# A change to a kernel

A Trainium2 kernel in Tile. Each change is traced through the code before it is run; then its result is given, and at the end why.

## The inputs

From the reference program:

~~~python
D_MODEL = 1024
BATCH = 1
SEQ = 1024
DEPTH = 2
GRID_W = 64
CTX_LEN = 256
EPS = 1e-6
ROPE_BASE = 10000.0
CONV_CH = 256
CONV_K = 31
RET_HEADS = 4
RET_DK = 64
RET_DV = 64
RET_CHUNK = 64
MLA_HEADS = 8
MLA_Q_RANK = 256
MLA_KV_RANK = 128
MLA_NOPE = 64
MLA_ROPE = 32
MLA_V = 64
D_MIX = CONV_CH + RET_HEADS * RET_DV + MLA_HEADS * MLA_V
PROJ_SIZES = (2 * CONV_CH, RET_HEADS * RET_DK, RET_HEADS * RET_DK, RET_HEADS * RET_DV, RET_HEADS * RET_DV,
              MLA_Q_RANK, MLA_KV_RANK, MLA_ROPE)
D_IN = 2 * CONV_CH + 2 * RET_HEADS * RET_DK + 2 * RET_HEADS * RET_DV + MLA_Q_RANK + MLA_KV_RANK + MLA_ROPE
D_FF = ((8 * D_MODEL // 3 + 255) // 256) * 256
ATTN_BLOCK = 128
kernel_name = "hybrid_conv_retention_mla_dit_block"
_drawn_inputs = setup_inputs
def setup_inputs(seed: int = 0) -> dict:
    key = jax.random.key(seed)
    ks = iter(jax.random.split(key, 32))
    L = DEPTH
    def nrm(shape, scale):
        return jax.random.normal(next(ks), shape, jnp.float32) * scale
    def gain(n):
        return 1.0 + nrm((L, n), 0.02)
    base = jnp.log1p(-jnp.power(2.0, -5.0 - jnp.arange(RET_HEADS, dtype=jnp.float32)))
    return {
        "x": nrm((BATCH, SEQ, D_MODEL), 1.0),
        "c": nrm((BATCH, D_MODEL), 1.0),
        "ctx": nrm((BATCH, CTX_LEN, D_MODEL), 1.0),
        "c_ctx": nrm((D_MODEL,), 1.0),
        "mod_w": nrm((L, D_MODEL, 6 * D_MODEL), 0.5 * D_MODEL ** -0.5),
        "mod_b": nrm((L, 6 * D_MODEL), 0.02),
        "pre1_g": gain(D_MODEL),
        "post1_g": gain(D_MODEL),
        "pre2_g": gain(D_MODEL),
        "post2_g": gain(D_MODEL),
        "w_in": nrm((L, D_MODEL, D_IN), D_MODEL ** -0.5),
        "conv_w": nrm((L, CONV_K, CONV_CH), CONV_K ** -0.5),
        "conv_b": nrm((L, CONV_CH), 0.02),
        "conv_ln_g": gain(CONV_CH),
        "conv_ln_b": nrm((L, CONV_CH), 0.02),
        "ret_log_decay": base[None, None, :] * jnp.exp(nrm((L, 2, RET_HEADS), 0.1)),
        "ret_gn_g": gain(RET_HEADS * RET_DV),
        "mla_q_norm_g": gain(MLA_Q_RANK),
        "mla_w_uq": nrm((L, MLA_Q_RANK, MLA_HEADS * (MLA_NOPE + MLA_ROPE)), MLA_Q_RANK ** -0.5),
        "mla_kv_norm_g": gain(MLA_KV_RANK),
        "mla_w_ukv": nrm((L, MLA_KV_RANK, MLA_HEADS * (MLA_NOPE + MLA_V)), MLA_KV_RANK ** -0.5),
        "w_out": nrm((L, D_MIX, D_MODEL), D_MIX ** -0.5),
        "ffn_w_in": nrm((L, D_MODEL, 2 * D_FF), D_MODEL ** -0.5),
        "ffn_w_out": nrm((L, D_FF, D_MODEL), D_FF ** -0.5),
    }
def setup_inputs(seed=0):
    import zlib
    import numpy as np
    out = dict(_drawn_inputs(seed))
    spreads = {}
    factors = {'pre1_g': 4.381,
     'post1_g': 6.546,
     'pre2_g': 5.027,
     'post2_g': 6.865,
     'conv_b': 5.706,
     'conv_ln_g': 35.566,
     'conv_ln_b': 36.165,
     'ret_gn_g': 8.0,
     'mla_q_norm_g': 8.0,
     'mla_kv_norm_g': 8.0}
    for name, (base, spread) in spreads.items():
        noise = np.random.default_rng([zlib.crc32(name.encode()), seed]).standard_normal(out[name].shape)
        drawn = base * np.exp(spread * noise) if base else spread * noise
        out[name] = __import__('jax').numpy.asarray(drawn.astype(out[name].dtype))
    for name, factor in factors.items():
        out[name] = (out[name] * factor).astype(out[name].dtype)
    return out
~~~

## The kernel

This version passes the check below. Parts that the changes do not touch are left out, as marked.

~~~python
import math
from contextlib import ExitStack
import numpy as np
import concourse.bass as bass
import concourse.tile as tile
from concourse import mybir
from concourse.masks import make_identity
F32 = mybir.dt.float32
F32R = mybir.dt.float32r
BF16 = mybir.dt.bfloat16
AF = mybir.ActivationFunctionType
ALU = mybir.AluOpType
AX = mybir.AxisListType
PSUM = bass.MemoryType.PSUM
DRAM = bass.MemoryType.DRAM
D = 1024
T = 1024
TC = 256
L = 2
# ... lines 20 to 24 left out
H_MLA = 8
NOPE = 64
ROPE = 32
DQ = NOPE + ROPE
FF = 2816
NJ = FF // 128
KT = D // 128
LAT = list(range(8))
CTX = [8, 9]
NTOK = T + TC
SCALE = DQ ** -0.5
NV = 89 + 48
def body(tc, I, out):
    nc = tc.nc
    mult, add, sub = ALU.mult, ALU.add, ALU.subtract
    def pool(name, bufs=1, space=None, side=None):
        kw = {}
        if space is not None:
            kw["space"] = space
        if side is not None:
            kw["side"] = side
        return tc.tile_pool(name=name, bufs=bufs, reuse_waits="tile", **kw)
    es = ExitStack()
    cp = es.enter_context(pool("const"))
    rawp = es.enter_context(pool("raw", 3))
    whp = es.enter_context(pool("wh", 4))
    wlp = es.enter_context(pool("wl", 4))
    smp = es.enter_context(pool("small", 4))
    drp = es.enter_context(tc.tile_pool(name="dram", bufs=1, space=DRAM))
    pst = [None]
    pools = {}
    def psum(**tags):
        if pst[0] is not None:
            pst[0].close()
        pst[0] = ExitStack()
        pools.clear()
        for tag, bufs in tags.items():
            pools[tag] = pst[0].enter_context(pool(f"ps_{tag}", bufs, PSUM))
    def bank(tag="mm", cols=512):
        return pools[tag].tile([128, cols], F32, name=tag, tag=tag)
    def tt(out, a, b, op, eng=None):
        (eng or nc.vector).tensor_tensor(out=out, in0=a, in1=b, op=op)
    def split(h, l, t, heng=None, leng=None):
        if heng is None:
            nc.scalar.copy(h, t)
        else:
            heng.tensor_copy(h, t)
        tt(l, t, h, sub, leng)
    def piece(src, n=1024, heng=None, leng=None):
        raw = rawp.tile([128, 1024], F32, name="raw", tag="raw")
        nc.sync.dma_start(out=raw[:, :n], in_=src)
        h = whp.tile([128, 1024], F32R, name="wh", tag="wh")
        l = wlp.tile([128, 1024], F32R, name="wl", tag="wl")
        split(h[:, :n], l[:, :n], raw[:, :n], heng, leng or nc.gpsimd)
        return h, l
    def mms(ps, xs, start=True, stop=True):
        for i, (a, b) in enumerate(xs):
            nc.tensor.matmul(ps, lhsT=a, rhs=b, start=start and i == 0, stop=stop and i == len(xs) - 1)
    class Ticks:
        def __init__(self):
            self.n, self.q = 0, []
        def later(self, d, f, *a):
            self.q.append((self.n + d, len(self.q), f, a))
        def run(self, until):
            while True:
                due = sorted(x[:2] for x in self.q if x[0] <= until)
                if not due:
                    return
                i = next(i for i, x in enumerate(self.q) if x[:2] == due[0])
                _, _, f, a = self.q.pop(i)
                f(*a)
        def tick(self):
            self.n += 1
            self.run(self.n)
# ... lines 99 to 104 stand in the diff
    cin = cp.tile([128, KT, 2], F32, name="cin")
    nc.sync.dma_start(out=cin, in_=I["cond"])
    vec = cp.tile([128, L, NV], F32, name="vec")
    O_PRE, O_CW, O_CB, O_LG, O_LB, O_GN, O_QN, O_KN, O_MB = (0, 8), 16, 78, 80, 82, 84, 86, 88, 89
    mh = cp.tile([128, 1], F32, name="mh")
    nc.vector.memset(mh, -0.5)
    ones = cp.tile([128, 2], F32, name="ones")
    nc.vector.memset(ones, 1.0)
    fold = cp.tile([5, 2], F32, name="fold")
    posd = cp.tile([128, 2, 128], F32, name="posd")
    posc = cp.tile([128, 4], F32, name="posc")
    cw = cp.tile([128, L, 2 * KW], F32, name="cw")
    cs = cp.tile([128, KT, 2], F32, name="cs")
    nc.scalar.activation(out=cs, in_=cin, func=AF.Tanh, scale=0.5)
    nc.vector.scalar_tensor_tensor(out=cs, in0=cs, scalar=1.0, in1=cin, op0=add, op1=mult)
    nc.vector.tensor_scalar_mul(cs, cs, 0.5)
    cst = cp.tile([128, KT, 2, 2], F32R, name="cst")
    nc.vector.tensor_copy(cst[:, :, :, 0], cs)
    tt(cst[:, :, :, 1], cs, cst[:, :, :, 0], sub)
    dT, xi, zeta, gC = [], [], [], []
    def load_consts():
        nc.sync.dma_start(out=vec, in_=I["vecs"].rearrange("l p n -> p l n"))
        nc.sync.dma_start(out=fold, in_=I["fold"])
    def decay_tables():
        nc.sync.dma_start(out=posd, in_=I["posd"])
        nc.sync.dma_start(out=posc, in_=I["posc"])
        nc.vector.tensor_scalar_mul(cw, vec[:, :, O_CW:O_CW + 2 * KW], 0.5)
        for l in range(L):
            lg = cp.tile([128, 2, H_RET], F32, name=f"lg{l}")
            nc.sync.dma_start(out=lg, in_=I["decay"][l:l + 1, :].to_broadcast([128, 2 * H_RET]))
            d = cp.tile([128, H_RET, 128], F32, name=f"dT{l}")
            for h in range(H_RET):
                nc.vector.tensor_scalar(out=d[:, h, :], in0=posd[:, 1, :], scalar1=lg[:, 1, h:h + 1], scalar2=None, op0=mult)
                nc.vector.scalar_tensor_tensor(out=d[:, h, :], in0=posd[:, 0, :], scalar=lg[:, 0, h:h + 1], in1=d[:, h, :],
                                               op0=mult, op1=add)
            nc.scalar.activation(out=d, in_=d, func=AF.Exp)
# ... lines 141 to 143 left out
            for i in range(2):
                nc.scalar.activation(out=x_[:, i, :], in_=lg[:, i, :], func=AF.Exp, scale=posc[:, i:i + 1])
                nc.scalar.activation(out=z_[:, i, :], in_=lg[:, i, :], func=AF.Exp, scale=posc[:, 2 + i:3 + i])
                nc.scalar.activation(out=g_[64 * i:64 * i + 64, :], in_=lg[64 * i:64 * i + 64, i, :], func=AF.Exp, scale=128.0)
            dT.append(d), xi.append(x_), zeta.append(z_), gC.append(g_)
    def rstd_of(ss, n, w=1):
        v = smp.tile([128, 4], F32, name="rv", tag="rv")
        nc.vector.tensor_scalar(out=v[:, :w], in0=ss, scalar1=1.0 / n, scalar2=EPS, op0=mult, op1=add)
        r = smp.tile([128, 4], F32, name="rr", tag="rr")
        tt(r[:, :w], v[:, :w], mh.to_broadcast([128, w]), ALU.pow, nc.gpsimd)
        return r
    modA, modS, modG = {}, {}, {}
    def mod_mm(l, s, mp, rp, tag, leng):
        rows = mp.tile([5, 1024], F32, name="rows", tag="rows")
        nc.sync.dma_start(out=rows[4:5, :], in_=I["mod_b"][l, s:s + 1, :])
        ps = [bank(tag) for _ in range(2)]
        for k in range(KT):
            raw = rp.tile([128, 1024], F32, name="raw", tag="raw")
            nc.sync.dma_start(out=raw, in_=I["mod_w"][l, k * 128:k * 128 + 128, s * D:s * D + D])
            h = whp.tile([128, 1024], F32R, name="wh", tag="wh")
            w = wlp.tile([128, 1024], F32R, name="wl", tag="wl")
            split(h, w, raw, None, leng)
            c4 = cst[:, k].rearrange("p a b -> p (a b)")
            for hf in range(2):
                c = slice(hf * 512, hf * 512 + 512)
                mms(ps[hf][:4], [(c4, h[:, c]), (c4, w[:, c])], k == 0, k == KT - 1)
        for hf in range(2):
            nc.scalar.copy(rows[0:4, hf * 512:hf * 512 + 512], ps[hf][:4])
# ... lines 172 to 198 left out
    def mod_vec(l, s, ws, mp, tag):
        accs = {w: mp.tile([128, 1024], F32, name=f"macc{w}", tag=f"macc{w}") for w in ws}
        for k in range(KT):
            raw = rawp.tile([128, 1024], F32, name="raw", tag="raw")
# ... lines 203 to 243 left out
    class Feat:
        def __init__(self, p, tag):
            self.h, self.l = [], []
            for g, n in enumerate((512, 512, 256)):
                self.h.append(p.tile([128, KT, n], F32R, name=f"{tag}h{g}"))
                self.l.append(p.tile([128, KT, n], F32R, name=f"{tag}l{g}"))
# ... lines 250 to 263 left out
    def modulate_pair(feat, tp, xns, tiles, A, S, tag, raw=None):
        w = 1 if tiles[0] >= 8 else 0
        g, o = tiles[0] // 4, (tiles[0] % 4) * 128
        for k0 in range(0, KT, 2):
# ... lines 268 to 278 left out
            for k in range(2):
                nc.scalar.activation(out=t[:, k], in_=pv[:, k], func=AF.Identity, scale=A[:, k0 + k, w:w + 1],
                                     bias=S[:, k0 + k, w:w + 1])
# ... lines 282 to 285 left out
    for t in CTX:
        xcur[t] = I["ctx"][0, (t - 8) * 128:(t - 8) * 128 + 128, :]
# ... lines 288 to 293 left out
    def postnorm(x, ys, us, G, dst, xeng):
        ss = smp.tile([128, 2], F32, name="ss2", tag="ss2")
        junk = smp.tile([128, 512], BF16, name="junk", tag="junk", bufs=1)
        for i, y in enumerate(ys):
            nc.scalar.activation(out=junk, in_=y, func=AF.Square, accum_out=ss[:, i:i + 1])
        s1 = smp.tile([128, 1], F32, name="s1", tag="s1")
        tt(s1, ss[:, 0:1], ss[:, 1:2], add)
        r = rstd_of(s1, D)
        for i in range(2):
            c = slice(i * 512, i * 512 + 512)
            nc.vector.scalar_tensor_tensor(out=us[i], in0=ys[i], scalar=r[:, :1], in1=G[:, c], op0=mult, op1=mult)
            tt(x[:, c], x[:, c], us[i], add, xeng)
        nc.scalar.dma_start(out=dst, in_=x)
    def new_x(l, i, t):
        if l == L - 1 and i == 1:
            return out[0, t * 128:t * 128 + 128, :]
        d = drp.tile([128, D], F32, name=f"xs{l}{i}{t}")
# ... lines 311 to 316 left out
    GR = [(0, 512), (512, 512), (1024, 256)]
    psum(mm=2, tr=4, aux=2)
    featp = ExitStack()
    feat = Feat(featp.enter_context(pool("hT0", side="right")), "f0")
    front = ExitStack()
    tp = front.enter_context(pool("pre0", 2))
    with ExitStack() as st:
        tp1 = st.enter_context(pool("pre1"))
        rp = st.enter_context(pool("praw", 5))
        raw0 = tp1.tile([128, KT, 512], F32, name="raw0")
        def norm_tile(t):
            x = load_x(tp, t)
            xn = tp.tile([128, D], F32, name="xn", tag="xn", bufs=4)
# ... lines 330 to 332 left out
            modulate_pair(None, tp, [norm_tile(a), norm_tile(a + 1)], (a, a + 1), None, None, "tr", raw0)
        load_consts()
        for s in (1, 0):
            mod_mm(0, s, tp1, rp, "mm", nc.vector)
        A, S = modA[0, 0], modS[0, 0]
        for k in range(KT):
            t = tp.tile([128, 512], F32, name="ht", tag="ht")
            nc.scalar.activation(out=t, in_=raw0[:, k], func=AF.Identity, scale=A[:, k, 0:1], bias=S[:, k, 0:1])
            split(feat.h[0][:, k], feat.l[0][:, k], t, nc.vector, nc.vector)
    def front_pair(a):
        xns = [norm_tile(a), norm_tile(a + 1)]
        tk.later(6, modulate_pair, feat, tp, xns, (a, a + 1), A, S, "aux")
    for i, a in enumerate((4, 6, 8)):
        tk.later(6 * i, front_pair, a)
    for l in range(L):
        last = l == L - 1
        tiles = LAT if last else LAT + CTX
        kvt = LAT + CTX
        groups = GR[:2] if last else GR
        V = vec[:, l]
# ... lines 353 to 359 stand in the diff
        AW = CW - 30
        y0 = cvp.tile([128, 2, CW], F32, name=f"cy{l}")
        offs = [15, 15 + 512, 15 + T + 15]
        for ct in range(2):
            nc.vector.memset(y0[:, ct, 0:15], 0.0)
            nc.vector.memset(y0[:, ct, 15 + T:30 + T], 0.0)
            if not last:
                nc.vector.memset(y0[:, ct, CW - 15:CW], 0.0)
        apcs = [[piece(I["w_a"][l, ct, kh]) for kh in range(2)] for ct in range(2)]
        tk.tick()
        for g, (o, n) in enumerate(groups):
            for ct in range(2):
                pp = [bank("mm") for _ in range(2)]
                for hf in range(2):
                    for k in range(KT):
                        wh, wl = apcs[ct][k // 4]
                        c = (k % 4) * 256 + hf * 128
                        xh, xl = feat.grp(k, g)
                        mms(pp[hf][:, :n], [(wh[:, c:c + 128], xh), (wh[:, c:c + 128], xl), (wl[:, c:c + 128], xh)],
                            k == 0, k == KT - 1)
                        if k % 2:
                            tk.tick()
                th = cvp.tile([128, 512], F32, name="th", tag="th")
                nc.scalar.activation(out=th[:, :n], in_=pp[1][:, :n], func=AF.Tanh, scale=0.5)
                nc.vector.scalar_tensor_tensor(out=y0[:, ct, offs[g]:offs[g] + n], in0=th[:, :n], scalar=1.0,
                                               in1=pp[0][:, :n], op0=add, op1=mult)
        if l == 0:
            tk.flush()
            decay_tables()
        tk.flush()
        front.close()
        acc = cvs.enter_context(pool(f"cacc{l}", side="right")).tile([128, 2, AW], F32, name=f"cacc{l}")
        rtp = rts.enter_context(pool(f"ret{l}"))
        ST = rtp.tile([128, 10, 256], F32, name=f"ST{l}")
        sp = sts.enter_context(pool(f"stage{l}", 2))
        nc.vector.memset(ST[:, 0, :], 0.0)
        def conv_taps():
            for ct in range(2):
                for j in range(KW):
                    w = cw[:, l, ct * KW + j:ct * KW + j + 1]
                    if j == 0:
                        nc.vector.tensor_scalar(out=acc[:, ct, :], in0=y0[:, ct, 0:AW], scalar1=w,
                                                scalar2=V[:, O_CB + ct:O_CB + ct + 1], op0=mult, op1=add)
                    else:
                        nc.vector.scalar_tensor_tensor(out=acc[:, ct, :], in0=y0[:, ct, j:j + AW], scalar=w, in1=acc[:, ct, :],
                                                       op0=mult, op1=add)
                    yield
        taps = conv_taps()
        def load_chunk(name, ncol):
            return [piece(I[name][l, kp], 2 * ncol) for kp in range(4)]
        def project(pcs, ncol, t):
            ps = bank("mm")
            for k in range(KT):
                wh, wl = pcs[k // 2]
                c = slice((k % 2) * ncol, (k % 2) * ncol + ncol)
                xh, xl = feat.tok(k, t)
                mms(ps[:, :ncol], [(xh, wh[:, c]), (xl, wh[:, c]), (xh, wl[:, c])], k == 0, k == KT - 1)
                if k % 2:
                    tk.tick()
            return ps
        def rope_tm(p, dst, tab, nh, f):
            w = 4 * f
            n = nh * w
            m1 = p.tile([128, 256], F32, name="m1", tag="m1", bufs=1)
            m2 = p.tile([128, 256], F32, name="m2", tag="m2", bufs=1)
            tt(m1[:, :n].rearrange("p (h w) -> p h w", h=nh), dst.rearrange("p (h w) -> p h w", h=nh),
               tab[:, 0:1, :].to_broadcast([128, nh, w]), mult, nc.gpsimd)
# ... lines 427 to 512 left out
        def ret_values(t, q, kv, qxT, stt, AT):
            po = bank("aux")
# ... lines 515 to 532 left out
        def ret_store(t, z):
            pt = bank("aux")
# ... lines 535 to 537 left out
            for i in range(2):
                nc.scalar.activation(out=m[:, i, :], in_=pt[:, i * 128:i * 128 + 128], func=AF.Copy,
                                     scale=V[:, O_GN + i:O_GN + i + 1])
# ... lines 541 to 544 left out
        pcs = load_chunk("w_kv", 512)
# ... lines 546 to 548 left out
        pcs = load_chunk("w_qg", 512)
# ... lines 550 to 553 left out
        pcs = load_chunk("w_c", 416)
# ... lines 555 to 558 left out
        cT = [cts.enter_context(pool(f"cT{l}{x}")).tile([128, 3, NTOK], F32R, name=f"cT{l}{x}") for x in "hl"]
        sts = ExitStack()
        sc = sts.enter_context(pool(f"stagec{l}", 2))
        krd = drp.tile([32, NTOK], F32, name=f"krd{l}")
        def evac_cq(t, ps):
            ss = smp.tile([128, 2], F32, name="ss2", tag="ss2")
            cq = sc.tile([128, 416], F32, name="cq", tag="cq", bufs=3)
            nc.scalar.copy(cq, ps[:, :416])
            junk = sc.tile([128, 256], F32, name="junk", tag="junk")
            nc.scalar.activation(out=junk, in_=cq[:, :256], func=AF.Square, scale=2.0 ** -0.5, accum_out=ss[:, 0:1])
            nc.scalar.activation(out=junk[:, :128], in_=cq[:, 256:384], func=AF.Square, accum_out=ss[:, 1:2])
# ... lines 570 to 572 left out
            if t < 8:
                tab = sc.tile([128, 2, 32], F32, name="rkr", tag="rkr")
                nc.sync.dma_start(out=tab, in_=I["rope_kr"][t])
                rope_tm(sc, cq[:, 384:], tab, 1, 8)
            tk.later(4, cq_transposes, t, cq)
        def cq_transposes(t, cq):
            pt = bank("aux")
            for i in range(4):
                w = 128 if i < 3 else 32
                nc.tensor.transpose(pt[:w, i * 128:i * 128 + 128], cq[:, i * 128:i * 128 + w], ident)
            ct = sc.tile([128, 4, 128], F32, name="ct", tag="ct")
            for i in range(3):
                nc.scalar.activation(out=ct[:, i, :], in_=pt[:, i * 128:i * 128 + 128], func=AF.Copy,
                                     scale=V[:, O_QN + i:O_QN + i + 1])
            nc.scalar.copy(ct[:32, 3, :], pt[:32, 384:512])
            c = slice(t * 128, t * 128 + 128)
            split(cT[0][:, :, c], cT[1][:, :, c], ct[:, :3, :], nc.vector, nc.vector)
            nc.sync.dma_start(out=krd[:, c], in_=ct[:32, 3, :])
        def conv_norm(t):
            c = t * 128 if t < 8 else (t * 128 + 15)
            ps = bank("ry")
            for i in range(2):
                nc.tensor.transpose(ps[:, i * 128:i * 128 + 128], acc[:, i, c:c + 128], ident)
# ... lines 596 to 601 left out
            nc.vector.tensor_scalar(out=z, in0=ps[:, :256], scalar1=mv[:, 0:1], scalar2=r[:, :1], op0=sub, op1=mult)
            tk.later(4, conv_store, t, z)
        def conv_store(t, z):
            pt = bank("rx")
            for i in range(2):
                nc.tensor.transpose(pt[:, i * 128:i * 128 + 128], z[:, i * 128:i * 128 + 128], ident)
            w = sc.tile([128, 2, 128], F32, name="cwv", tag="cwv")
            for i in range(2):
                nc.scalar.activation(out=w[:, i, :], in_=pt[:, i * 128:i * 128 + 128], func=AF.Identity,
                                     scale=V[:, O_LG + i:O_LG + i + 1], bias=V[:, O_LB + i:O_LB + i + 1])
            th = sc.tile([128, 2, 128], F32, name="cth", tag="cth")
            nc.scalar.activation(out=th, in_=w, func=AF.Tanh, scale=0.5)
            nc.vector.tensor_scalar(out=th, in0=th, scalar1=0.5, scalar2=0.5, op0=mult, op1=add)
            tt(w, w, th, mult, nc.gpsimd)
            nc.sync.dma_start(out=mix[t][:, 0:2, :], in_=w)
        for t, ps in first:
            evac_cq(t, ps)
        for i, t in enumerate(kvt[2:]):
            for j in range(2):
                if 2 * i + j < len(tiles):
                    tk.later(1 + 2 * j, conv_norm, tiles[2 * i + j])
            evac_cq(t, project(pcs, 416, t))
        tk.flush()
# ... lines 625 to 651 stand in the diff
        nc.sync.dma_start(out=rtab, in_=I["rope_q"])
        pp2 = prs.enter_context(pool(f"prep{l}", 3, side="right"))
        kd = [drp.tile([128, NTOK], F32, name=f"kd{l}{i}") for i in range(4)]
        qd = [drp.tile([DQ, NTOK], F32, name=f"qd{l}{i}") for i in range(H_MLA)]
        wh, wl = piece(I["w_ukv"][l])
        for o, n in GR:
            for pr in range(4):
                ps = bank("mm")
                c = slice(pr * 128, pr * 128 + 128)
                xh, xl = cT[0][:, 2, o:o + n], cT[1][:, 2, o:o + n]
                mms(ps[:, :n], [(wh[:, c], xh), (wh[:, c], xl), (wl[:, c], xh)])
                t = pp2.tile([128, 512], F32, name="kt", tag="kt")
                nc.vector.tensor_copy(t[:, :n], ps[:, :n])
                nc.sync.dma_start(out=kd[pr][:, o:o + n], in_=t[:, :n])
        wq = [piece(I["w_uq"][l, k]) for k in range(2)]
        def qproj(ps, ci, o, n):
            c = slice(ci * 128, ci * 128 + 128)
            for k in range(2):
                xh, xl = cT[0][:, k, o:o + n], cT[1][:, k, o:o + n]
                mms(ps, [(wq[k][0][:, c], xh), (wq[k][0][:, c], xl), (wq[k][1][:, c], xh)], k == 0, k == 1)
        def q_nope(pr):
            for o, n in groups:
                ps = bank("mm")
                qproj(ps[:, :n], pr, o, n)
                t = pp2.tile([128, 512], F32, name="qt", tag="qt")
                nc.scalar.copy(t[:, :n], ps[:, :n])
                for i in range(2):
                    nc.sync.dma_start(out=qd[2 * pr + i][0:NOPE, o:o + n], in_=t[i * 64:i * 64 + 64, :n])
        def q_rope(qu):
            for o, n in groups:
                ps = bank("mm")
                qproj(ps[:, :n], 4 + qu, o, n)
                t = pp2.tile([128, 512], F32, name="qr", tag="qr")
                if o < T:
                    ps2 = bank("mm")
                    qproj(ps2[:, :n], 6 + qu, o, n)
                    t2 = pp2.tile([128, 512], F32, name="qr2", tag="qr2")
                    tt(t[:, :n], ps[:, :n], rtab[:, 0, o:o + n], mult)
                    tt(t2[:, :n], ps2[:, :n], rtab[:, 1, o:o + n], mult)
                    tt(t[:, :n], t[:, :n], t2[:, :n], add, nc.gpsimd)
                else:
                    nc.vector.tensor_copy(t[:, :n], ps[:, :n])
                for i in range(4):
                    nc.sync.dma_start(out=qd[4 * qu + i][NOPE:DQ, o:o + n], in_=t[i * 32:i * 32 + 32, :n])
        def values(t_):
            ps = bank("aux")
# ... lines 698 to 824 stand in the diff
        ws = ExitStack()
        w1 = ws.enter_context(pool(f"wo{l}"))
        w2 = ws.enter_context(pool(f"wo2{l}", 2))
        ys = {t: w1.tile([128, 512], F32, name=f"ys{l}{t}") for t in tiles}
        G = None
        prv = []
        seq = [(hf, t) for hf in range(2) for t in tiles]
        ms = {}
# ... lines 833 to 839 stand in the diff
        fetch(0)
        fetch(1)
        todo = iter(())
        mvs = ExitStack()
        if l == 0:
            mp = mvs.enter_context(pool("mod0"))
            def mods():
                for s in (2, 4, 3):
                    yield from mod_vec(0, s, (0, 1), mp, "tr")
            todo = mods()
        for i, (hf, t) in enumerate(seq):
            if hf == 1 and t == 0:
                for _ in todo:
                    pass
                mvs.close()
                w3 = ws.enter_context(pool(f"wo3{l}", 2))
            if t == 0:
                pcs = load_wo(1) if hf else wo_pcs
            m_h, m_l = ms.pop(i)
            ps = bank("mm")
            for k in range(KT):
                wh, wl = pcs[k // 2]
                c = slice((k % 2) * 512, (k % 2) * 512 + 512)
                mms(ps, [(m_h[:, k], wh[:, c]), (m_l[:, k], wh[:, c]), (m_h[:, k], wl[:, c])], k == 0, k == KT - 1)
                if k % 2:
                    tk.tick()
                    next(todo, None)
            fetch(i + 2)
            if hf == 0:
                nc.scalar.copy(ys[t], ps)
                continue
            y1 = w3.tile([128, 512], F32, name="y1", tag="y1", bufs=5)
            if t in (0, 8):
                G = load_G(w1, l, 0, 0 if t < 8 else 1)
            x = load_x(w3, t)
            postnorm(x, (ys[t], ps), (ys[t], y1), G, new_x(l, 0, t), nc.vector)
            rms_tile(x, (ys[t], y1), (ys[t], y1))
            prv.append((ys[t], y1))
            if len(prv) == 2:
                tk.later(10, modulate_pair, feat, w3, prv, (t - 1, t), modA[l, 1], modS[l, 1], "tr")
                prv = []
        tk.flush()
        ws.close()
        psum(pu=2, pg=2, po=4)
        fs = ExitStack()
        yp = fs.enter_context(pool(f"fy{l}"))
        ya = [yp.tile([128, 1024], F32, name=f"ya{l}{t}") for t in tiles]
        gps = ExitStack()
        gp = gps.enter_context(pool(f"fg{l}", 3, side="right"))
        f3 = gps.enter_context(pool(f"ft{l}", 2, side="right"))
        mvs = ExitStack()
        todo = iter(())
        if not last:
            mp = mvs.enter_context(pool(f"mv{l}"))
            def mods():
                yield from mod_vec(0, 5, (0, 1), mp, "po")
                for s in range(6):
                    yield from mod_vec(1, s, (0, 1) if s < 2 else (0,), mp, "po")
            todo = mods()
        def ffn_in(pcs, g):
            o, n = groups[g]
            pu, pg = bank("pu"), bank("pg")
            for hf, ps in enumerate((pg, pu)):
                for k in range(KT):
                    wh, wl = pcs[k // 4]
                    c = (k % 4) * 256 + (1 - hf) * 128
                    xh, xl = feat.grp(k, g)
                    mms(ps[:, :n], [(wh[:, c:c + 128], xh), (wh[:, c:c + 128], xl), (wl[:, c:c + 128], xh)], k == 0, k == KT - 1)
                    if k % 2:
                        tk.tick()
            th = f3.tile([128, 512], F32, name="fth", tag="fth")
            nc.scalar.activation(out=th[:, :n], in_=pg[:, :n], func=AF.Tanh, scale=0.5)
            nc.vector.scalar_tensor_tensor(out=th[:, :n], in0=th[:, :n], scalar=1.0, in1=pg[:, :n], op0=add, op1=mult)
            nc.vector.scalar_tensor_tensor(out=th[:, :n], in0=th[:, :n], scalar=0.5, in1=pu[:, :n], op0=mult, op1=mult)
            gh = gp.tile([128, 512], F32R, name="gh", tag="gh")
            gl = gp.tile([128, 512], F32R, name="gl", tag="gl")
            split(gh[:, :n], gl[:, :n], th[:, :n], None, nc.gpsimd)
            return gh, gl
        def ffn_out(j, t, hf, c, gh, gl, wh, wl):
            d = slice(hf * 512, hf * 512 + 512)
            ps = bank("po")
            mms(ps, [(gh[:, c], wh[:, d]), (gl[:, c], wh[:, d]), (gh[:, c], wl[:, d])])
            y = ya[t][:, d]
            if j == 0:
                nc.scalar.copy(y, ps)
            else:
                tt(y, y, ps, add)
        for j in range(NJ):
            pcs = [piece(I["ffn_in"][l, j, kh]) for kh in range(2)]
# ... lines 929 to 935 left out
        for _ in todo:
# ... lines 937 to 940 left out
        psum(mm=4, rx=1, ry=1, aux=2)
# ... lines 942 to 997 left out
def _layout(i):
# ... lines 999 to 1020 left out
    def pairs(u, g):
# ... lines 1022 to 1051 left out
~~~

## The check

Each version is built for the chip and then run in the instruction-level simulator with its race detector on. The run must end, and the outputs must be finite and agree with the reference within bounds. A version can fail by a data race, a semaphore race, a deadlock, NaN or inf, wrong values, a read of memory that it has not written, or a refusal by the build. The simulator fills memory that was never written with NaN and refuses most reads of bytes that still belong to an earlier tile. Tile gives a tile its slot at its first write; tiles of one tag take their slots in the order in which the code first writes them, while other ready work may be reordered; a deadlock over slots is found when the kernel is built.

## Change 1, to the kernel above

~~~diff
--- before.py
+++ after.py
@@ -99,6 +99,8 @@
         def flush(self):
             while self.q:
                 self.tick()
+    class Unit:
+        pass
     tk = Ticks()
     ident = cp.tile([128, 128], F32, name="ident")
     make_identity(nc, ident)
@@ -353,7 +355,7 @@
         f_, b_ = slice(0, 64), slice(64, 128)
         if l == 0:
             psum(mm=4, rx=1, ry=1, aux=2)
-        mix = {t: drp.tile([128, 8, 128], F32, name=f"mix{l}{t}") for t in tiles}
+        mix = {t: drp.tile([128, 4, 128], F32, name=f"mix{l}{t}") for t in tiles}
         cts, cvs, rts, sts = ExitStack(), ExitStack(), ExitStack(), ExitStack()
         cvp = cvs.enter_context(pool(f"conv{l}", side="right"))
         CW = 15 + T + 15 + (0 if last else TC + 15)
@@ -625,27 +627,31 @@
         sts.close()
         cvs.close()
         featp.close()
-        vst = ExitStack()
-        Vt = vst.enter_context(pool(f"V{l}", side="right")).tile([128, 10, 512], F32, name=f"Vt{l}")
         ats = ExitStack()
         kp_ = ats.enter_context(pool(f"attk{l}", 2, side="right"))
         qp_ = ats.enter_context(pool(f"attq{l}", 3, side="right"))
+        vd = drp.tile([10, 128, 512], F32, name=f"vd{l}")
+        attd = [drp.tile([128, 4, n], F32, name=f"attd{l}{g}") for g, (_, n) in enumerate(groups)]
         def load_head(h):
-            kraw = kp_.tile([DQ, NTOK], F32, name="kraw", tag="kraw")
-            nc.sync.dma_start(out=kraw[0:NOPE, :], in_=kd[h // 2][(h % 2) * 64:(h % 2) * 64 + 64, :])
-            nc.sync.dma_start(out=kraw[NOPE:DQ, :], in_=krd)
-            kh = kp_.tile([DQ, NTOK], F32R, name="kh", tag="kh")
-            kl = kp_.tile([DQ, NTOK], F32R, name="kl", tag="kl")
-            split(kh, kl, kraw, nc.vector, nc.gpsimd if h else nc.vector)
-            vhl = kp_.tile([128, 10, 128], F32R, name="vhl", tag="vhl")
-            split(vhl[:, :, 0:64], vhl[:, :, 64:128], Vt[:, :, h * 64:h * 64 + 64], nc.vector, nc.vector)
-            return kh, kl, vhl
-        def load_q(h, o, n):
-            qraw = qp_.tile([DQ, 512], F32, name="qraw", tag="qraw", bufs=2)
-            nc.sync.dma_start(out=qraw[:, :n], in_=qd[h][:, o:o + n])
+            u = Unit()
+            raw = kp_.tile([DQ, NTOK], F32, name="kq", tag="kq")
+            nc.sync.dma_start(out=raw[0:NOPE, :], in_=kd[h // 2][(h % 2) * 64:(h % 2) * 64 + 64, :])
+            nc.sync.dma_start(out=raw[NOPE:DQ, :], in_=krd)
+            u.kh = kp_.tile([DQ, NTOK], F32R, name="kh", tag="kh")
+            u.kl = kp_.tile([DQ, NTOK], F32R, name="kl", tag="kl")
+            split(u.kh, u.kl, raw, None if h else nc.vector, nc.vector)
+            u.q = kp_.tile([DQ, NTOK], F32, name="kq", tag="kq")
+            nq = groups[-1][0] + groups[-1][1]
+            nc.sync.dma_start(out=u.q[:, :nq], in_=qd[h][:, :nq])
+            u.v = kp_.tile([128, 10, 64], F32, name="vr", tag="vr")
+            nc.sync.dma_start(out=u.v, in_=vd[:, :, h * 64:h * 64 + 64].rearrange("t p d -> p t d"))
+            u.vhl = kp_.tile([128, 10, 128], F32R, name="vhl", tag="vhl")
+            split(u.vhl[:, :, 0:64], u.vhl[:, :, 64:128], u.v, nc.vector, nc.vector)
+            return u
+        def load_q(u, o, n):
             qh = qp_.tile([DQ, 512], F32R, name="qh", tag="qh")
             ql = qp_.tile([DQ, 512], F32R, name="ql", tag="ql")
-            split(qh[:, :n], ql[:, :n], qraw[:, :n], nc.vector, nc.vector)
+            split(qh[:, :n], ql[:, :n], u.q[:, o:o + n], nc.vector, nc.vector)
             return qh, ql
         prs = ExitStack()
         rtab = prs.enter_context(pool(f"rtab{l}", side="right")).tile([128, 2, T], F32, name=f"rtab{l}")
@@ -698,127 +704,156 @@
             c = slice(t_ * 128, t_ * 128 + 128)
             xh, xl = cT[0][:, 2, c], cT[1][:, 2, c]
             mms(ps, [(xh, wh[:, 512:]), (xl, wh[:, 512:]), (xh, wl[:, 512:])])
-            nc.scalar.copy(Vt[:, t_, :], ps)
+            t = pp2.tile([128, 512], F32, name="vt", tag="kt")
+            nc.scalar.copy(t, ps)
+            nc.sync.dma_start(out=vd[t_], in_=t)
         q_rope(0)
-        q_nope(0)
         for t_ in kvt:
             values(t_)
+        q_nope(0)
         for pr in range(1, 4):
             if pr == 2:
-                head0, q00 = load_head(0), load_q(0, *groups[0])
+                heads = {0: load_head(0)}
+                qs = {(0, 0): load_q(heads[0], *groups[0])}
                 q_rope(1)
             q_nope(pr)
         prs.close()
         cts.close()
         def load_wo(hf):
             return [piece(I["w_out"][l, hf, kp], leng=None if kp % 2 else nc.vector) for kp in range(4)]
-        psum(S=2, mm=2)
-        pp_ = ats.enter_context(pool(f"attp{l}", 3, side="right"))
+        psum(S=2, po=1, mm=1)
+        pp_ = ats.enter_context(pool(f"attp{l}", 2, side="right"))
         tp_ = ats.enter_context(pool(f"attt{l}", 2, side="right"))
-        tf_ = ats.enter_context(pool(f"attf{l}", 4, side="right"))
-        sm_ = ats.enter_context(pool(f"atts{l}", 2, side="right"))
-        class Unit:
-            pass
-        def scores(u):
+        sm_ = ats.enter_context(pool(f"atts{l}", 1, side="right"))
+        onesq = sm_.tile([128, 64], F32, name="onesq")
+        nc.vector.memset(onesq, 1.0)
+        def scores(u, P):
             nk = len(u.kts) * 128
             k0 = u.kts[0] * 128
             ps = bank("S", 1536)
-            qs = slice(u.qo, u.qo + 128)
             for c in range(0, nk, 512):
                 n = min(512, nk - c)
                 kc = slice(k0 + c, k0 + c + n)
-                mms(ps[:, c:c + n], [(u.qh[:, qs], u.kh[:, kc]), (u.ql[:, qs], u.kh[:, kc]), (u.qh[:, qs], u.kl[:, kc])])
-                if c + n < nk:
-                    yield
+                mms(ps[:, c:c + n], [(u.qh, u.hd.kh[:, kc]), (u.ql, u.hd.kh[:, kc]), (u.qh, u.hd.kl[:, kc])])
             mx = smp.tile([128, 1], F32, name="mx", tag="mx")
             nc.vector.reduce_max(out=mx, in_=ps[:, :nk], axis=AX.X)
             nm = smp.tile([128, 1], F32, name="nm", tag="nm")
             nc.vector.tensor_scalar_mul(nm, mx, -SCALE)
             sm = smp.tile([128, 1], F32, name="sm", tag="sm")
-            u.P = pp_.tile([128, NTOK], F32, name="P", tag="P")
-            nc.scalar.activation(out=u.P[:, :nk], in_=ps[:, :nk], func=AF.Exp, scale=SCALE, bias=nm, accum_out=sm)
-            rs = smp.tile([128, 1], F32, name="rs", tag="rs")
-            nc.vector.reciprocal(rs, sm)
-            u.dg = sm_.tile([128, 128], F32, name="dg", tag="dg", bufs=5)
-            nc.vector.tensor_scalar_mul(u.dg, ident, rs)
-            yield
-        def transposed(p, i):
-            u = p.units[i]
-            nkt = len(u.kts)
+            nc.scalar.activation(out=P, in_=ps[:, :nk], func=AF.Exp, scale=SCALE, bias=nm, accum_out=sm)
+            u.rs = smp.tile([128, 1], F32, name="rs", tag="rs", bufs=16)
+            nc.vector.reciprocal(u.rs, sm)
+            u.P = P
+        def weights(us, ps):
+            for i, u in enumerate(us):
+                dg = sm_.tile([128, 128], F32, name="dg", tag="dg", bufs=3)
+                nc.vector.tensor_scalar_mul(dg, ident, u.rs)
+                nc.tensor.matmul(ps[:64, i * 128:i * 128 + 128], lhsT=onesq, rhs=dg, start=True, stop=True)
+        def store(h, g, a, o1):
+            nc.sync.dma_start(out=attd[g][(h % 2) * 64:(h % 2) * 64 + 64, h // 2, a:a + o1.shape[1]], in_=o1)
+        def blocks(us, T1):
+            PT = tp_.tile([128, 4, 4, 320], F32, name="PT", tag="PT")
+            for s in range(4):
+                for a in range(4):
+                    c = (a + s) % 4
+                    nc.sync.dma_start(out=PT[32 * c:32 * c + 32, a], in_=T1[32 * a:32 * a + 32, c])
+            us[0].PT = PT
+            us[0].ch = {}
+        def split_chunk(us, i):
+            h = whp.tile([128, 1024], F32R, name="wh", tag="wh").rearrange("p (q n) -> p q n", n=64)
+            w = wlp.tile([128, 1024], F32R, name="wl", tag="wl").rearrange("p (q n) -> p q n", n=64)
+            src = us[0].PT.rearrange("p a u n -> p (a u) n")[:, :, i * 64:i * 64 + 64]
+            split(h, w, src, None, nc.gpsimd)
+            us[0].ch[i] = (h, w)
+        def weigh_chunk(us, i):
+            u = us[0]
             if i == 0:
-                p.PTh = tp_.tile([128, 10, 2, 128], F32R, name="PTh", tag="PTh")
-                p.PTl = tp_.tile([128, 10, 2, 128], F32R, name="PTl", tag="PTl")
-            for c in range(0, nkt, 4):
-                n = min(4, nkt - c)
-                ps = bank("mm")
-                for j in range(n):
-                    nc.tensor.transpose(ps[:, j * 128:j * 128 + 128], u.P[:, (c + j) * 128:(c + j) * 128 + 128], ident)
-                t = tf_.tile([128, 4, 128], F32, name="pt", tag="pt")
-                nc.scalar.copy(t[:, :n], ps[:, :n * 128].rearrange("p (k q) -> p k q", q=128))
-                split(p.PTh[:, c:c + n, i, :], p.PTl[:, c:c + n, i, :], t[:, :n], nc.vector, nc.gpsimd)
-                yield
-        def weigh(p, i):
-            u = p.units[0]
-            nkt = len(u.kts)
-            if i == 0:
-                p.po = bank("mm")
-            po = p.po
-            for j in range(i * nkt // 2, (i + 1) * nkt // 2):
-                for x, pt in enumerate((p.PTh, p.PTl)):
-                    nc.tensor.matmul(po[:, :256], lhsT=u.vhl[:, u.kts[j], :], rhs=pt[:, j].rearrange("p a q -> p (a q)"),
-                                     start=j == 0 and x == 0, stop=j == nkt - 1 and x == 1)
-            if i == 0:
+                u.po = bank("po")
+            for j in range(2):
+                for x, pt in enumerate(u.ch[i]):
+                    nc.tensor.matmul(u.po, lhsT=u.hd.vhl[:, 2 * i + j, :], rhs=pt[:, :, j * 32:j * 32 + 32],
+                                     start=i + j + x == 0, stop=i + j + x == 6)
+            if i < 4:
                 return
-            for a in range(2):
-                nc.tensor.matmul(po[:64, 256 + a * 128:384 + a * 128], lhsT=onesq, rhs=p.units[a].dg, start=True, stop=True)
-            o2 = sm_.tile([64, 256], F32, name="o2", tag="o2")
-            nc.scalar.copy(o2, po[64:128, :256])
-            o1 = sm_.tile([64, 256], F32, name="o1", tag="o1")
-            tt(o1, po[0:64, :256], o2, add)
-            tt(o1, po[0:64, 256:], o1, mult)
-            for a in range(2):
-                nc.sync.dma_start(out=mix[p.qt + a][(p.h % 2) * 64:(p.h % 2) * 64 + 64, 4 + p.h // 2, :],
-                                  in_=o1[:, a * 128:a * 128 + 128])
-        onesq = sm_.tile([128, 64], F32, name="onesq", tag="onesq", bufs=1)
-        nc.vector.memset(onesq, 1.0)
-        pairs = []
-        def advance(p):
-            pairs.append(p)
-            prev = pairs[-2] if len(pairs) > 1 else None
-            prev2 = pairs[-3] if len(pairs) > 2 else None
-            for i in range(2):
-                steps = [scores(p.units[i])] if p is not None else []
-                if prev is not None:
-                    steps.insert(0, transposed(prev, i))
-                while steps:
-                    steps = [x for x in steps if next(x, steps) is not steps]
-            if prev2 is not None:
-                weigh(prev2, 0)
-                weigh(prev2, 1)
-        todo = [(h, o, n, a) for h in range(H_MLA) for o, n in groups for a in range(0, n, 256)]
-        heads, qs = {0: head0}, {(0, groups[0][0]): q00}
-        for i, (h, o, n, a) in enumerate(todo):
-            for h2, o2, n2, _ in todo[i:i + 3]:
+            pr = bank("mm")
+            weights(us, pr)
+            o2 = sm_.tile([64, 512], F32, name="o2", tag="o2")
+            nc.scalar.copy(o2, u.po[64:128, :])
+            o1 = sm_.tile([64, 512], F32, name="o1", tag="o1")
+            tt(o2, u.po[0:64, :], o2, add)
+            tt(o1.rearrange("p (u a i) -> p u a i", u=4, a=4), o2.rearrange("p (a u i) -> p u a i", u=4, a=4),
+               pr[:64].rearrange("p (u a i) -> p u a i", u=4, a=4), mult)
+            store(u.h, u.g, 0, o1)
+        def direct_transposes(us):
+            nkt = len(us[0].kts)
+            n = len(us)
+            ps = bank("S", 1536)
+            for i, u in enumerate(us):
+                for j in range(nkt):
+                    nc.tensor.transpose(ps[:, (j * n + i) * 128:(j * n + i) * 128 + 128], u.P[:, j * 128:j * 128 + 128], ident)
+            t = pp_.tile([128, NTOK], F32, name="P", tag="P")
+            nc.scalar.copy(t[:, :n * nkt * 128], ps[:, :n * nkt * 128])
+            us[0].t = t
+        def direct_weigh(us):
+            u, n = us[0], len(us) * 128
+            po = bank("mm")
+            for j, kt in enumerate(u.kts):
+                nc.tensor.matmul(po[:64, :n], lhsT=u.hd.v[:, kt, :], rhs=u.t[:, j * n:j * n + n],
+                                 start=j == 0, stop=j == len(u.kts) - 1)
+            weights(us, po[:, 256:])
+            o1 = sm_.tile([64, 512], F32, name="o1", tag="o1")
+            nc.scalar.copy(o1[:, :n], po[:64, :n])
+            tt(o1[:, :n], o1[:, :n], po[:64, 256:256 + n], mult)
+            store(u.h, u.g, u.a, o1[:, :n])
+        todo = [(h, g) for h in range(H_MLA) for g in range(len(groups))]
+        if not last:
+            todo[-2:] = [todo[-1], todo[-2]]
+        todo = [(h, g, groups[g][1] // 128) for h, g in todo]
+        steps = Ticks()
+        nstep = 0
+        for ti, (h, g, n) in enumerate(todo):
+            for h2, g2, _ in todo[ti:ti + 2]:
                 if h2 not in heads:
                     heads[h2] = load_head(h2)
-                if (h2, o2) not in qs:
-                    qs[h2, o2] = load_q(h2, o2, n2)
-            if i == len(todo) - 8:
+                if (h2, g2) not in qs:
+                    qs[h2, g2] = load_q(heads[h2], *groups[g2])
+            if ti == len(todo) - 2:
                 wo_pcs = load_wo(0)
-            p = Unit()
-            p.h, p.qt, p.units = h, (o + a) // 128, []
-            for j in range(2):
+            us = []
+            direct = n < 4 or ti in (0, len(todo) - 1)
+            for a in range(n):
                 u = Unit()
-                u.kts = kvt if o < T else CTX
-                u.qo = a + j * 128
-                u.kh, u.kl, u.vhl = heads[h]
-                u.qh, u.ql = qs[h, o]
-                p.units.append(u)
-            advance(p)
-        advance(None)
-        advance(None)
+                u.h, u.g, u.a, u.hd = h, g, a * 128, heads[h]
+                u.kts = kvt if g < 2 else CTX
+                u.qh, u.ql = (x[:, a * 128:a * 128 + 128] for x in qs[h, g])
+                us.append(u)
+                if a == 0 and n == 4:
+                    T1 = tp_.tile([128, 4, 4, 320], F32, name="T1", tag="T1" if ti else "PT")
+                if direct and n == 4:
+                    P = T1.rearrange("p c u n -> p (c u n)")[:, a * NTOK:a * NTOK + NTOK]
+                    scores(u, P)
+                    d = (1 + 2 * a) if ti == 0 else 1
+                    steps.later(d, direct_transposes, [u])
+                    steps.later(d + 1, direct_weigh, [u])
+                else:
+                    P = pp_.tile([128, NTOK], F32, name="P", tag="P")[:, :len(u.kts) * 128]
+                    scores(u, P)
+                    if not direct:
+                        nc.vector.transpose(out=T1[:, :, a].rearrange("p c (k i) -> p k c i", i=32),
+                                            in_=P.rearrange("p (k c i) -> p k c i", c=4, i=32))
+                if n == 4 or a == 1:
+                    steps.tick()
+            if n < 4:
+                steps.later(1, direct_transposes, us)
+                steps.later(2, direct_weigh, us)
+            elif not direct:
+                blocks(us, T1)
+                for i in range(5):
+                    d = 4 + min(i, 3)
+                    steps.later(d, split_chunk, us, i)
+                    steps.later(d + 1, weigh_chunk, us, i)
+        steps.flush()
         ats.close()
-        vst.close()
         psum(mm=4, tr=4)
         featp = ExitStack()
         feat = Feat(featp.enter_context(pool(f"hT{l}b", side="right")), f"f{l}b")
@@ -833,7 +868,9 @@
         def fetch(i):
             if i < len(seq):
                 mr = w2.tile([128, 8, 128], F32, name="mr", tag="mr")
-                nc.sync.dma_start(out=mr, in_=mix[seq[i][1]])
+                t = seq[i][1]
+                nc.sync.dma_start(out=mr[:, 0:4], in_=mix[t])
+                nc.sync.dma_start(out=mr[:, 4:8], in_=attd[t // 4][:, :, t % 4 * 128:t % 4 * 128 + 128])
                 m = [w2.tile([128, 8, 128], F32R, name=f"m_{x}", tag=f"m_{x}") for x in "hl"]
                 split(m[0], m[1], mr, nc.vector, nc.gpsimd)
                 ms[i] = m
~~~

### Trace

1. The hunks, in order.
- `class Unit` moves up.
- `mix` shrinks to [128, 4, 128].
- `Vt` leaves SBUF. DRAM tiles `vd` and `attd` are new. `load_head` uses tag "kq" twice (`raw`, `u.q`) and tag "vr". `load_q` reads `u.q`.
- `values` stores through tag "kt" to `vd`. `q_nope(0)` moves after `values`.
- PSUM becomes S=2, po=1, mm=1. `attp` has 2 bufs, `atts` 1, `attt` holds tags "T1" and "PT".
- New DVE transpose, `blocks`, `split_chunk`, `weigh_chunk`, direct path, `steps` queue.
- `fetch` reads `mix[t]` and `attd`.

2. PSUM: S is 1536 fp32 = 3 banks × 2 = 6, plus po 1 and mm 1, giving 8 of 8.

3. SBUF per partition, layer 0, attention phase.
- Persistent: raw 3×4096, wh 4×4096, wl 4×4096 = 45056. Const is about 8.2 KiB and small about 2.5 KiB.
- `attk`: kq, kh, kl 3×2×5120 = 30720, vr 5120, vhl 10240, total 46080.
- `attq`: 6×2048 = 12288. `attp`: 10240.
- `attt`: 128×4×4×320 fp32 is 20480 per partition, 2 tags × 2 = 81920.
- `atts`: 256 + 1536 + 2048 + 2048 = 5888.
- Without const and small the sum is 201472; with them it is about 212400.

The Trainium skill, SBUF — State Buffer, gives about 208 KiB usable. Part of const (lines 141 to 143, line 172 onward) and part of the small tags are left out, so the exact total cannot be formed. The estimate lies less than 1 KiB under the limit, and the question stays open.

4. Tag "kq", 2 slots. The write order is raw0, q0, raw1, q1, and so on. raw1 takes raw0's slot after its split. q1 needs raw1's slot, freed after its split, or q0's, freed after every `load_q` of head 0.
- At ti=0, `todo[0:2]` loads qs(0,1); at ti=1 it loads qs(0,2).
- At ti=2, `load_head(1)` is written, with head 0's loads already issued.
- In layer 1, ti=0 loads (0,1) before `load_head(1)` at ti=1.
- With the swap, (7,0), (7,2), (7,1), no head follows.

No cycle forms here. `u.q[:, :nq]` has nq = 1280 or 1024, which matches the columns that `q_nope` and `q_rope` write for `groups`. Head 0 needs `qd[0]` from `q_rope(0)` and `q_nope(0)`, and `vd` from all ten `values`; all are issued before pr == 2.

5. The `steps` clock in layer 0. Each head adds 4+4+1 = 9 ticks.
- ti=0 is direct. Unit a is scheduled at n=a with d=1+2a, so transposes fall at 1, 4, 7, 10 and weighs at 2, 5, 8, 11.
- ti=1 runs ticks 5 to 8, then schedules split chunks at 12, 13, 14, 15, 15 and weighs at 13, 14, 15, 16, 16.
- ti=2 runs tick 9 and schedules its transposes at 10 and its weigh at 11.
- ti=3 runs ticks 10 to 13, with splits at 17, 18, 19, 20, 20 and weighs at 18, 19, 20, 21, 21.
- ti=4 runs ticks 14 to 17, with splits from 21 and weighs at 22 to 25.

At tick 16 chunk 4 was split at 15, so `u.ch[4]` exists.

6. Tag "PT", 2 slots. Tile A is ti=0's T1, last read at tick 10. B is written by ti=1's `blocks` at n=8 and read until tick 15. C (ti=3, n=13) takes A's slot. D (ti=4, n=17) takes B's slot, freed at 15. E (ti=6, n=22) needs C, whose last split is at 20. F (n=26) needs D, last split at 24. Every reader precedes the reuse. Layer 1 has 8 ticks per head: a PT written at n is read until n+7 and reused at n+8. A follows the same order, since C is written at n=12.

7. Tag "P", 2 slots, shared with `direct_transposes`' `t`. Do three tiles ever need to be live at once?
- At ti=1, P tiles are freed by the DVE transpose written right after each. t(a=2) is written at tick 7 and read at tick 8; between them comes only P(a=3), so two are live.
- ti=2 is a CTX group, n=2: `P = pp_.tile(...)` for a=0 and a=1. Both are read only by `direct_transposes(us)`, scheduled by `steps.later(1, ...)` at n=9, so due at 10. Both slots are held.
- ti=3, a=0: `P = pp_.tile([128, NTOK], ...)` and `scores(u, P)` are written before `steps.tick()` reaches 10. This third P needs a slot held by a ctx P.
- Tag order among "P" tiles: Pc0, Pc1, P3, then at tick 10 t(a=3 of ti=0), then t_ctx.

Pc0 and Pc1 are released by the ctx PE transposes, which read them and write a new "S" tile. The question moves to that tag.

8. Tag "S", 2 slots. The write order is S_c0, S_c1, S3 (scores of ti=3, a=0), S_t (tick 10, ti=0's a=3, queued first), S_ctx (tick 10, second).
- S3 is released by the Exp `nc.scalar.activation(out=P, ...)`, which needs the slot for P3.
- S_t is written by transposes that read tile A, so it can be written. It is released by `nc.scalar.copy(t[...], ps[...])`, whose `t` is a "P" tile ordered after P3.
- S_ctx needs a slot, and S3 and S_t hold both.
- P3 waits for Pc0 or Pc1, which wait for the S_ctx transposes, which wait for S3 or S_t, which wait for "P" slots.

This is a closed cycle. Tiles of one tag are first written in code order, so S_ctx cannot pass S3 or S_t.

9. Is the queue order at tick 10 right? The sort key is (due, len(q) at insertion). For a=3, inserted at n=3, the queue holds a1's two and a2's two entries, so the key is 4. For ctx, at n=9 the queue holds a3's two plus ten chunk entries, so the key is 12. The a=3 transposes run first, which confirms step 8. For later heads only S3 and S_ctx compete, so head 0 of layer 0 is the case that locks.

10. Remaining places, briefly.
- `weigh_chunk`: start fires when i+j+x == 0. The stop test i+j+x == 6 holds only for i=4, j=1, x=1, because i=4 needs j+x=2.
- Keys: `blocks` puts key offset 32c+i of key tile k onto partitions 32c onward. Chunk i covers k = 2i and 2i+1, matching `vhl[:, 2*i+j]`.
- `o2` is ordered (a u i), and the rearrange maps it to (u a i).
- `direct_weigh` opens `weights` in the same bank after the value group has ended. First_mm clears bits, not data, per the Trainium skill, PSUM — Partial Sum Buffer.
- `attd[t // 4]` covers tiles 8 and 9 at columns 0 and 128.
- The 4-D access patterns of the DVE transpose remain unconfirmed by the printed lines.

11. Weighing. The slot cycle between "P" and "S" at tick 10 of layer 0 follows from the written order alone and holds on every schedule; the build would find it. A space refusal is possible but is not shown by the sum. The forecast is a deadlock.

Verdict before the run: it deadlocks (chance of passing: 7 in 100).

### Result

The version deadlocked.

~~~text
DeadlockException: Deadlock detected!
Tile vr_4787 (needed by I-4788, InstDMACopy from kernel.py::647) is waiting for a slot of tag 'vr' (without tag= or offset=, a tile's tag is its name) of pool 'attk0' (bufs=2); all of that tag's slots are held by vr_3981, vr_4424.
Tile raw_6975 (needed by I-6976, InstDMACopy from kernel.py::75) is waiting for a slot of tag 'raw' (without tag= or offset=, a tile's tag is its name) of pool 'raw' (bufs=3); all of that tag's slots are held by raw_6957, raw_6963, raw_6969.
Tile S_4497 (needed by I-4498, InstMatmult from kernel.py::793) is waiting for a slot of tag 'S' (without tag= or offset=, a tile's tag is its name) of pool 'ps_S' (bufs=2); all of that tag's slots are held by S_4465, S_4484.
Tile P_4464 (needed by I-4480, InstActivation from kernel.py::743) is waiting for a slot of tag 'P' (without tag= or offset=, a tile's tag is its name) of pool 'attp0' (bufs=2); all of that tag's slots are held by P_4433, P_4446.
Tile dg_4719 (needed by I-4720, InstTensorScalarPtr from kernel.py::750) is waiting for a slot of tag 'dg' (without tag= or offset=, a tile's tag is its name) of pool 'atts0' (bufs=3); all of that tag's slots are held by dg_4535, dg_4545, dg_4548.
Tile qh_4792 (needed by I-4794, InstTensorCopy from kernel.py::71) is waiting for a slot of tag 'qh' (without tag= or offset=, a tile's tag is its name) of pool 'attq0' (bufs=3); all of that tag's slots are held by qh_4429, qh_4459, qh_4625.
Tile kq_5173 (needed by I-5174, InstDMACopy from kernel.py::645) is waiting for a slot of tag 'kq' (without tag= or offset=, a tile's tag is its name) of pool 'attk0' (bufs=2); all of that tag's slots are held by kq_4785, kq_5166.
Tile kh_5169 (needed by I-5171, InstTensorCopy from kernel.py::69) is waiting for a slot of tag 'kh' (without tag= or offset=, a tile's tag is its name) of pool 'attk0' (bufs=2); all of that tag's slots are held by kh_4418, kh_4781.
[cut]
~~~

## Trying a fix

Step 8 found it: `P_4464` is the third P, held off by context tiles `P_4433` and `P_4446`; their transposes wait as `S_4497` behind `S_4465` and `S_4484`. Context transposes must precede that P. `load_wo(0)` similarly takes all four "wh" slots before remaining `split_chunk` calls.

~~~diff
--- before.py
+++ after.py
@@ -818,6 +818,4 @@
                 if (h2, g2) not in qs:
                     qs[h2, g2] = load_q(heads[h2], *groups[g2])
-            if ti == len(todo) - 2:
-                wo_pcs = load_wo(0)
             us = []
             direct = n < 4 or ti in (0, len(todo) - 1)
@@ -845,6 +843,6 @@
                     steps.tick()
             if n < 4:
-                steps.later(1, direct_transposes, us)
-                steps.later(2, direct_weigh, us)
+                direct_transposes(us)
+                steps.later(1, direct_weigh, us)
             elif not direct:
                 blocks(us, T1)
@@ -854,4 +852,5 @@
                     steps.later(d + 1, weigh_chunk, us, i)
         steps.flush()
+        wo_pcs = load_wo(0)
         ats.close()
         psum(mm=4, tr=4)
~~~

`S_ctx` now precedes the next group's scores, so both context tiles are released before another P is written; `t` reuses one of their slots. The four `w_out` pieces come after the last chunk split. Neither edit adds a buffer. The near-full SBUF total of step 3 and the unconfirmed patterns of the DVE transpose remain the risks, but a pass is more likely than not. Chance of passing: 66 in 100.

The patched version passed the check.

The run confirms that the patched version, not run on a chip, builds and passes. It cures the fault for the check. The context transposes lose their one-tick delay, and the first `w_out` pieces are now written after `steps.flush()`, giving up their place among the last attention groups. No run tested either change alone: the "wh" fault, although the printed code shows it, was not reported by itself.

## Why change 1 failed

The rule is the check's: tiles of one tag are first written in code order. Before the change, "P" had three slots, and its tiles were released by transposes into `bank("mm")`, copied to "pt" tiles, so that a release needed no further "S" or "P" tile.

It also decides "wh". In layer 0, `load_wo(0)` is written at ti=22, with n=67, while splits of (6,1) and all five of (7,0) come later. Its pieces hold all four slots until `w_out` matmuls that need those heads' results. Before the change, attention chunks took no "wh" slot.

On a chip. The build stops while the instructions are being ordered, so no program exists and nothing reaches a chip.

The trace in hindsight. The forecast of a deadlock was right, and steps 7 and 8 decided it. The ticks of step 5 and the queue keys 4 and 12 of step 9 recount correctly.

A false claim, step 9: "For later heads only S3 and S_ctx compete". Head 7's context group is followed by the direct group (7,1), whose a=0 transposes take a third "S" tile at that tick. Its scores go into `T1`, so no lock follows there.

The trace missed the "wh" order around `load_wo(0)`. Step 3 rested on left-out lines for const and small; the patched version keeps the same pools and passes, so the space suffices. It also keeps the DVE transpose of step 10, so build and simulator accept it.

To carry over. When deferred steps share small pool tags, list the tiles of each tag in written order, at the ticks where queued steps from different groups coincide and around every prefetch that takes the same slots. Check that no holder's releasing instruction needs a tile that must itself wait, directly or through another tag, for that holder's slot.
